# Rebalancing the front end: interleaved norm and transpose drains, a shared low-part split for xr, and gate-branch products moved into an earlier recurrent unit

A Trainium2 kernel in raw Bass, reviewed for correctness before it was run.

## The reference

~~~python
import jax, jax.numpy as jnp
from jax import lax
import numpy as np
D_MODEL = 1024
BATCH = 1
SEQ = 256
DEPTH = 1
DEC_BATCH = 1
DEC_SEQ = 512
PAST_LEN = 128
D_REC = 512
N_REC_HEADS = 8
REC_HEAD = D_REC // N_REC_HEADS
CONV_W = 4
CONV_LEFT = 2
LRU_C = 8.0
D_SGU = 512
N_SGU_HEADS = 8
SGU_HEAD = D_SGU // N_SGU_HEADS
CHUNK = 128
D_MIX = D_REC + D_SGU
D_IN = 2 * D_REC + 2 * D_SGU
N_GROUPS = 4
N_EXP_PER_GROUP = 4
N_EXPERTS = N_GROUPS * N_EXP_PER_GROUP
TOP_K = 2
D_EXPERT = 512
D_PLE = 256
EPS = 1e-6
kernel_name = "hymba_style_rglru_sgu_hiermoe_encoder"
def rms_norm(x, g):
    xf = x.astype(jnp.float32)
    y = xf * lax.rsqrt(jnp.mean(xf * xf, axis=-1, keepdims=True) + EPS)
    return (y * g.astype(jnp.float32)).astype(x.dtype)
def layer_norm(x, g, b):
    xf = x.astype(jnp.float32)
    mu = jnp.mean(xf, axis=-1, keepdims=True)
    xc = xf - mu
    var = jnp.mean(xc * xc, axis=-1, keepdims=True)
    y = xc * lax.rsqrt(var + EPS) * g.astype(jnp.float32) + b.astype(jnp.float32)
    return y.astype(x.dtype)
def centred_depthwise_conv(x, w, b):
    s = x.shape[1]
    xp = jnp.pad(x, ((0, 0), (CONV_LEFT, CONV_W - 1 - CONV_LEFT), (0, 0)))
    return sum(xp[:, k:k + s] * w[k] for k in range(CONV_W)) + b
def _lru_combine(left, right):
    a_l, h_l = left
    a_r, h_r = right
    return a_l * a_r, a_r * h_l + h_r
def rg_lru_direction(x, w_a, b_a, w_x, b_x, lam, reverse):
    bsz, s, _ = x.shape
    xh = x.reshape(bsz, s, N_REC_HEADS, REC_HEAD)
    r = jax.nn.sigmoid(jnp.einsum('bshi,hij->bshj', xh, w_a).reshape(bsz, s, D_REC) + b_a)
    i = jax.nn.sigmoid(jnp.einsum('bshi,hij->bshj', xh, w_x).reshape(bsz, s, D_REC) + b_x)
    log_a = -LRU_C * r * jax.nn.softplus(-lam.astype(jnp.float32))
    a = jnp.exp(log_a)
    mult = jnp.sqrt(-jnp.expm1(2.0 * log_a))
    _, h = lax.associative_scan(_lru_combine, (a, mult * (i * x)), axis=1, reverse=reverse)
    return h
def recurrent_group(xr, gr, conv_w, conv_b, w_a, b_a, w_x, b_x, lam):
    xc = centred_depthwise_conv(xr, conv_w, conv_b).astype(jnp.float32)
    h = (rg_lru_direction(xc, w_a[0], b_a[0], w_x[0], b_x[0], lam[0], False)
         + rg_lru_direction(xc, w_a[1], b_a[1], w_x[1], b_x[1], lam[1], True))
    return h.astype(xr.dtype) * jax.nn.gelu(gr)
def spatial_gating_group(u, v, ln_g, ln_b, w_s, b_s):
    bsz, s, _ = v.shape
    vn = layer_norm(v, ln_g, ln_b).reshape(bsz, s // CHUNK, CHUNK, N_SGU_HEADS, SGU_HEAD)
    mixed = jnp.einsum('hts,bnshc->bnthc', w_s, vn) + b_s.T[:, :, None]
    return u * mixed.reshape(bsz, s, D_SGU)
def hierarchical_moe(n, w_rg, b_rg, w_re, b_re, w1, w3, w2):
    bsz, s, d = n.shape
    t = n.reshape(bsz * s, d)
    g_prob = jax.nn.softmax((t @ w_rg).astype(jnp.float32) + b_rg.astype(jnp.float32), axis=-1)
    g_top, g_idx = lax.top_k(g_prob, 1)
    e_logits = ((t @ w_re).astype(jnp.float32) + b_re.astype(jnp.float32)).reshape(-1, N_GROUPS, N_EXP_PER_GROUP)
    e_logits = jnp.take_along_axis(e_logits, g_idx[:, :, None], axis=1)[:, 0]
    e_top, e_idx = lax.top_k(jax.nn.softmax(e_logits, axis=-1), TOP_K)
    weights = g_top * (e_top / jnp.sum(e_top, axis=-1, keepdims=True))
    expert_id = g_idx * N_EXP_PER_GROUP + e_idx
    gate = jnp.einsum('mk,mke->me', weights,
                      jax.nn.one_hot(expert_id, N_EXPERTS, dtype=jnp.float32)).astype(n.dtype)
    out = jnp.zeros_like(t)
    for e in range(N_EXPERTS):
        hdn = jax.nn.silu(t @ w1[e]) * (t @ w3[e])
        out = out + gate[:, e:e + 1] * (hdn @ w2[e])
    return out.reshape(bsz, s, d)
def encoder_trunk(x, p, W):
    h = x
    for l in range(DEPTH):
        n = rms_norm(h, W['g_mix'][l])
        z = n @ W['w_in'][l]
        xr, gr, zu, zv = jnp.split(z, [D_REC, 2 * D_REC, 2 * D_REC + D_SGU], axis=-1)
        y_rec = recurrent_group(xr, gr, W['conv_w'][l], W['conv_b'][l], W['lru_w_a'][l], W['lru_b_a'][l],
                                W['lru_w_x'][l], W['lru_b_x'][l], W['lru_lambda'][l])
        y_sgu = spatial_gating_group(jax.nn.gelu(zu), jax.nn.gelu(zv), W['sgu_ln_g'][l], W['sgu_ln_b'][l],
                                     W['sgu_w_s'][l], W['sgu_b_s'][l])
        merged = jnp.concatenate([rms_norm(y_rec, W['g_rec_out'][l]), rms_norm(y_sgu, W['g_sgu_out'][l])], axis=-1)
        h = h + merged @ W['w_out'][l]
        h = h + hierarchical_moe(rms_norm(h, W['g_ffn'][l]), W['w_router_group'][l], W['b_router_group'][l],
                                 W['w_router_expert'][l], W['b_router_expert'][l],
                                 W['w_exp_gate'][l], W['w_exp_up'][l], W['w_exp_down'][l])
        gate = jax.nn.sigmoid(rms_norm(h, W['g_ple'][l]) @ W['w_ple_gate'][l])
        h = h + gate * (p[l] @ W['w_ple_proj'][l])
    return rms_norm(h, W['g_final'])
def setup_inputs(seed: int = 0) -> dict:
    key = jax.random.key(seed)
    ks = jax.random.split(key, 40)
    f32 = jnp.float32
    def nrm(i, shape, scale):
        return scale * jax.random.normal(ks[i], shape, f32)
    def gain(i, shape):
        return 1.0 + 0.1 * jax.random.normal(ks[i], shape, f32)
    u = jax.random.uniform(ks[10], (DEPTH, 2, D_REC), f32, minval=0.9, maxval=0.999)
    s = u ** (1.0 / LRU_C)
    lru_lambda = jnp.log(s) - jnp.log1p(-s)
    return {
        "x_prompt": nrm(0, (BATCH, SEQ, D_MODEL), 1.0),
        "x_sample": nrm(1, (DEC_BATCH, DEC_SEQ, D_MODEL), 1.0),
        "p_prompt": nrm(2, (DEPTH, BATCH, SEQ, D_PLE), 1.0),
        "p_sample": nrm(3, (DEPTH, DEC_BATCH, DEC_SEQ, D_PLE), 1.0),
        "g_mix": gain(4, (DEPTH, D_MODEL)),
        "w_in": nrm(5, (DEPTH, D_MODEL, D_IN), D_MODEL ** -0.5),
        "conv_w": nrm(6, (DEPTH, CONV_W, D_REC), CONV_W ** -0.5),
        "conv_b": nrm(7, (DEPTH, D_REC), 0.02),
        "lru_w_a": nrm(8, (DEPTH, 2, N_REC_HEADS, REC_HEAD, REC_HEAD), REC_HEAD ** -0.5),
        "lru_b_a": nrm(9, (DEPTH, 2, D_REC), 0.1),
        "lru_w_x": nrm(11, (DEPTH, 2, N_REC_HEADS, REC_HEAD, REC_HEAD), REC_HEAD ** -0.5),
        "lru_b_x": nrm(12, (DEPTH, 2, D_REC), 0.1),
        "lru_lambda": lru_lambda,
        "sgu_ln_g": gain(13, (DEPTH, D_SGU)),
        "sgu_ln_b": nrm(14, (DEPTH, D_SGU), 0.02),
        "sgu_w_s": nrm(15, (DEPTH, N_SGU_HEADS, CHUNK, CHUNK), CHUNK ** -0.5),
        "sgu_b_s": gain(16, (DEPTH, N_SGU_HEADS, CHUNK)),
        "g_rec_out": gain(17, (DEPTH, D_REC)),
        "g_sgu_out": gain(18, (DEPTH, D_SGU)),
        "w_out": nrm(19, (DEPTH, D_MIX, D_MODEL), D_MIX ** -0.5),
        "g_ffn": gain(20, (DEPTH, D_MODEL)),
        "w_router_group": nrm(21, (DEPTH, D_MODEL, N_GROUPS), D_MODEL ** -0.5),
        "b_router_group": nrm(22, (DEPTH, N_GROUPS), 0.01),
        "w_router_expert": nrm(23, (DEPTH, D_MODEL, N_EXPERTS), D_MODEL ** -0.5),
        "b_router_expert": nrm(24, (DEPTH, N_EXPERTS), 0.01),
        "w_exp_gate": nrm(25, (DEPTH, N_EXPERTS, D_MODEL, D_EXPERT), D_MODEL ** -0.5),
        "w_exp_up": nrm(26, (DEPTH, N_EXPERTS, D_MODEL, D_EXPERT), D_MODEL ** -0.5),
        "w_exp_down": nrm(27, (DEPTH, N_EXPERTS, D_EXPERT, D_MODEL), D_EXPERT ** -0.5),
        "g_ple": gain(28, (DEPTH, D_MODEL)),
        "w_ple_gate": nrm(29, (DEPTH, D_MODEL, D_MODEL), D_MODEL ** -0.5),
        "w_ple_proj": nrm(30, (DEPTH, D_PLE, D_MODEL), D_PLE ** -0.5),
        "g_final": gain(31, (D_MODEL,)),
    }
def reference(x_prompt, x_sample, p_prompt, p_sample, g_mix, w_in, conv_w, conv_b, lru_w_a, lru_b_a,
              lru_w_x, lru_b_x, lru_lambda, sgu_ln_g, sgu_ln_b, sgu_w_s, sgu_b_s, g_rec_out, g_sgu_out,
              w_out, g_ffn, w_router_group, b_router_group, w_router_expert, b_router_expert,
              w_exp_gate, w_exp_up, w_exp_down, g_ple, w_ple_gate, w_ple_proj, g_final):
    W = {
        'g_mix': g_mix, 'w_in': w_in, 'conv_w': conv_w, 'conv_b': conv_b,
        'lru_w_a': lru_w_a, 'lru_b_a': lru_b_a, 'lru_w_x': lru_w_x, 'lru_b_x': lru_b_x,
        'lru_lambda': lru_lambda, 'sgu_ln_g': sgu_ln_g, 'sgu_ln_b': sgu_ln_b,
        'sgu_w_s': sgu_w_s, 'sgu_b_s': sgu_b_s, 'g_rec_out': g_rec_out, 'g_sgu_out': g_sgu_out,
        'w_out': w_out, 'g_ffn': g_ffn, 'w_router_group': w_router_group,
        'b_router_group': b_router_group, 'w_router_expert': w_router_expert,
        'b_router_expert': b_router_expert, 'w_exp_gate': w_exp_gate, 'w_exp_up': w_exp_up,
        'w_exp_down': w_exp_down, 'g_ple': g_ple, 'w_ple_gate': w_ple_gate,
        'w_ple_proj': w_ple_proj, 'g_final': g_final,
    }
    y_prompt = encoder_trunk(x_prompt, p_prompt, W)
    y_sample = encoder_trunk(x_sample, p_sample, W)
    return (y_prompt, y_sample)
_drawn_inputs = setup_inputs
def setup_inputs(seed=0):
    import zlib
    import numpy as np
    out = dict(_drawn_inputs(seed))
    spreads = {}
    factors = {'lru_b_a': 2.974,
     'sgu_ln_b': 3.462,
     'b_router_group': 3.594,
     'b_router_expert': 15.054,
     'g_ple': 4.012}
    for name, (base, spread) in spreads.items():
        noise = np.random.default_rng([zlib.crc32(name.encode()), seed]).standard_normal(out[name].shape)
        drawn = base * np.exp(spread * noise) if base else spread * noise
        out[name] = __import__('jax').numpy.asarray(drawn.astype(out[name].dtype))
    for name, factor in factors.items():
        out[name] = (out[name] * factor).astype(out[name].dtype)
    return out
~~~

## The kernel before

This version passed the check below.

Parts that the change does not touch are left out, as marked.

~~~python
from contextlib import ExitStack
import concourse.bass as bass
from concourse import mybir
F32 = mybir.dt.float32
F32R = mybir.dt.float32r
BF16 = mybir.dt.bfloat16
I32 = mybir.dt.int32
ALU = mybir.AluOpType
ACT = mybir.ActivationFunctionType
AX = mybir.AxisListType
P = 128
D = 1024
KD = D // P
NPROMPT, NSAMPLE = 256, 512
NTOK = NPROMPT + NSAMPLE
NT = NTOK // P
SEGS = [(0, NPROMPT), (NPROMPT, NSAMPLE)]
DR = 512
C4 = DR // P
NH = 8
HD = DR // NH
NG, NEG = 4, 4
NE = NG * NEG
DE = 512
F4 = DE // P
DPLE = 256
EPS = 1e-6
CAP = 160
CAP2 = CAP - P
MAX_OVER = 2 * NTOK // CAP
NROUND = NE + MAX_OVER
NSLOT = NROUND * CAP
CLASSES = (64, 80, 96, 112, 128, 144, 160)
NYG = 8
MASKED = -3.0e38
CONV_W, CONV_B, B_A, B_X, LAM, G_REC, G_SGU, B_S = 0, 16, 20, 28, 36, 44, 48, 52
NPAR = 60
def hybrid_encoder_kernel(nc, x_prompt, x_sample, p_prompt, p_sample, g_mix, w_in, conv_w, conv_b, lru_w_a,
# ... lines 39 to 42 left out
    n2_dram = nc.dram_tensor("n2_scratch", (NTOK, D), F32, kind="Internal").ap()
    y_dram = nc.dram_tensor("y_scratch", (NSLOT, D), F32, kind="Internal").ap()
# ... lines 45 to 47 left out
    with ExitStack() as ctx:
        def sb(name, shape, dt=F32):
            return ctx.enter_context(nc.sbuf_tensor(name, shape, dt))
        def sem(name):
            return ctx.enter_context(nc.semaphore(name))
# ... lines 53 to 79 left out
        SPLIT = {"xr": (0, 1), "v": (2, 3), "u": (4, 0), "gr": (1, 2), "wo0": (3, 4), "wo1": (0, 1)}
# ... lines 81 to 83 left out
        u_tm = regN[:, NT * DR:2 * NT * DR].rearrange("p (i d) -> p i d", i=NT)
        gr = regN[:, 0:C4 * NTOK].rearrange("p (c t) -> p c t", c=C4)
        TR, TI, A0, TT, HF = (regR[:, j * NTOK:(j + 1) * NTOK] for j in range(5))
        xc = regX[:, :].rearrange("p (c t) -> p c t", c=C4)
# ... lines 88 to 138 left out
        bank = [ctx.enter_context(nc.psum_tensor(f"bank{b}", [P, 512], F32)) for b in range(8)]
        x_in = [sem(f"x_in{i}") for i in range(NT)]
        ring_in = [sem(f"ring_in{s}") for s in range(6)]
        par_in = sem("par_in")
# ... lines 143 to 168 left out
        t_full, t_drained = sem("t_full"), sem("t_drained")
        gu_full, silu_done, hid_done = sem("gu_full"), sem("silu_done"), sem("hid_done")
        ylo_full, yhi_full = sem("ylo_full"), sem("yhi_full")
        tlo_full, thi_full = sem("tlo_full"), sem("thi_full")
        ylo_drained, yhi_drained = sem("ylo_drained"), sem("yhi_drained")
        y_stored = [sem("y_stored0"), sem("y_stored1")]
        yg_in = [sem(f"yg_in{b}") for b in range(NYG)]
        p_in = sem("p_in")
        moe_added = sem("moe_added")
        gF_in, pgm_done = sem("gF_in"), sem("pgm_done")
        fin_sumsq, fin_rstd, fin_norm = sem("fin_sumsq"), sem("fin_rstd"), sem("fin_norm")
        stored = sem("stored")
        groups = [(f"nT{i}{j}", "dve") for i in range(NT) for j in range(2)]
        groups += [("par", "dve")]
        groups += [(f"xr{c}{s}", "dve") for c in range(C4) for s in range(2)]
        groups += [(f"wsT{j}", "act") for j in range(2)]
        fillers = [[f"v{2 * j + a}" for a in range(2)] for j in range(3)]
        fillers += [[f"u{2 * j + a}" for a in range(2)] for j in range(3)]
        fillers += [[f"mix{hh}" for hh in range(NH)], [f"gr{c}{s}" for c in range(C4) for s in range(2)]]
        for unit in range(8):
            groups += [(f"gate{unit}{g}{s}", "act") for g in range(2) for s in range(2)]
            groups += [(x, "dve" if x[:3] == "mix" else "act") for x in fillers[unit]]
        groups += [(f"ysT{c}{s}", "dve") for c in range(C4) for s in range(2)]
        first_half = [("s", i) for i in range(4)] + [("ssq", 0)] + [("r", i) for i in range(4)]
        first_half += [(g, i) for i in range(4, NT) for g in "sr"]
        groups += [("ssq" if g == "ssq" else f"out{i}0{g}", "dve") for g, i in first_half]
        pT_groups = [(f"pT{k}{s}", "act" if s else "dve") for k in range(2) for s in range(2)]
        for i in range(NT + 2):
            if i < NT:
                groups += [(f"out{i}1{g}", "dve") for g in "sr"]
            if i == NT:
                groups += pT_groups
            if 1 <= i <= NT:
                groups += [(f"n2T{i - 1}{j}", "act" if j else "dve") for j in range(2)]
            if i >= 2:
                groups += [(f"route{i - 2}", "dve")]
        groups += [("rank", "dve")]
# ... lines 206 to 210 left out
        NGROUP = len(groups)
# ... lines 212 to 224 left out
        drainer = dict(allgroups)
        def ps(name):
            return bank[number[name] % 8]
        def wait_full(eng, name):
            eng.wait_ge(filled, number[name] + 1)
        def wait_drained(eng, name):
            eng.wait_ge(act_drained if drainer[name] == "act" else dve_drained, drain_count[name])
        def wait_bank(pe, name):
            n = number[name]
            if n >= 8 and not NGROUP <= n < NGROUP + 8:
                wait_drained(pe, allgroups[n - 8][0])
        class Chain:
            def __init__(self, eng, s):
                self.eng, self.sem, self.n = eng, s, 0
            def link(self, ins):
                self.n += 1
                ins.then_inc(self.sem, 1)
                self.eng.wait_ge(self.sem, self.n)
        ssum, rstd = tiny(6 * 3), tiny(6 * 3)
        fsum, frstd = tiny(6), tiny(6)
        bn, mv, lvar, lrstd = tiny(6 * NT), tiny(2 * NT), tiny(NT), tiny(NT)
# ... lines 246 to 263 left out
        work = [regR[:, j * 160:j * 160 + NT * NE] for j in range(10)]
        oh1, oh2, chose, prefix, rank, slotm, lt = (w.rearrange("p (i e) -> p i e", i=NT) for w in work[:7])
        pick = work[7].rearrange("p (i e) -> p i e", i=NT)
        choseb = sb("choseb", [P, NT * NE], BF16)
        nexp, over, incl, excl, base = (tiny(NE) for _ in range(5))
        oq = regR[:, 1600:1600 + 4 * NE].rearrange("p (q e) -> p q e", q=4)
        ojn = regR[:, 1700:1700 + MAX_OVER * NE].rearrange("p (j e) -> p j e", j=MAX_OVER)
        oj2 = regR[:, 1900:1900 + MAX_OVER * NE].rearrange("p (j e) -> p j e", j=MAX_OVER)
        jexp, jfirst, jcnt = (tiny(MAX_OVER) for _ in range(3))
        T_NUM, T_EXP, T_COUNT = 0, 1, 16
        def yg(n):
            b = n % NYG
            return ring[:, 4 + b // 4, (b % 4) * D:(b % 4 + 1) * D]
        def moe_slots(par):
            return (1, 2, 3) if par == 0 else (4, 5, 0)
        QW = 1024
        def split_high(act, unit):
            lo, hi = SPLIT[unit]
            act.wait_ge(ring_in[lo], 32 if unit == "wo1" else 16)
            for q in range(4):
                c = slice(q * QW, (q + 1) * QW)
                nc.scalar.activation(ringR[:, hi, c], ring[:, lo, c], ACT.Copy).then_inc(hi_ready[unit], 1)
        def split_low(eng, engine, unit):
            lo, hi = SPLIT[unit]
            for q in range(4):
                c = slice(q * QW, (q + 1) * QW)
                eng.wait_ge(hi_ready[unit], q + 1)
                engine.tensor_tensor(ringR[:, lo, c], ring[:, lo, c], ringR[:, hi, c].bitcast(F32), ALU.subtract).then_inc(lo_ready[unit], 1)
        def both_parts(unit):
            return tuple(ringR[:, s, :].rearrange("p (k n) -> p k n", k=KD) for s in reversed(SPLIT[unit]))
        block = ctx.enter_context(nc.Block())
        @block.sync
        def _(sp):
            for i in range(NT):
                sp.dma_start(h[:, i, :], token_rows(x_prompt, x_sample, i)).then_inc(x_in[i], 16)
                if i == 0:
                    sp.dma_start(gB[:], g_mix[0].partition_broadcast(P)).then_inc(gB_in, 16)
            def load_in(s, col):
                sp.dma_start(slot3(s), w_in[:, col:col + DR].rearrange("(k p) n -> p k n", p=P)).then_inc(ring_in[s], 16)
            rows = lambda w, pat, **kw: w.rearrange(pat, **kw)
            for at_row, src in ((CONV_W, rows(conv_w, "k (c p) -> (k c) p", p=P)), (CONV_B, rows(conv_b, "o (c p) -> (o c) p", p=P)),
                                (B_A, rows(lru_b_a, "d (c p) -> (d c) p", p=P)), (B_X, rows(lru_b_x, "d (c p) -> (d c) p", p=P)),
                                (LAM, rows(lru_lambda, "d (c p) -> (d c) p", p=P)), (G_REC, rows(g_rec_out, "o (c p) -> (o c) p", p=P)),
# ... lines 307 to 324 left out
            sp.dma_start(br[:, NG:], b_router_expert[0].partition_broadcast(P)).then_inc(wr_in, 16)
            wait_full(sp, f"xr{C4 - 1}1")
            load_in(1, DR)
            sp.wait_ge(consts, 16)
# ... lines 329 to 339 left out
            for j, (s, last) in enumerate(((3, "v5"), (0, "u5"))):
                wait_full(sp, last)
                sp.dma_start(slot3(s), w_out[:, j * 512:(j + 1) * 512].rearrange("(k p) n -> p k n", p=P)).then_inc(ring_in[s], 16)
            wait_full(sp, f"gr{C4 - 1}1")
            for i in range(NT):
                sp.dma_start(h[:, i, :], token_rows(x_prompt, x_sample, i)).then_inc(x_in[i], 16)
            def load_weights(s, src, e, waits):
                for sm, value in waits:
# ... lines 348 to 386 left out
            sp.wait_ge(stored, 16 * NT)
        @block.gpsimd
        def _(pool):
            nc.gpsimd.memset(wbd, 0.0).then_inc(consts, 1)
            nc.gpsimd.memset(zeros[:], 0.0).then_inc(consts, 1)
            nc.gpsimd.memset(ident[:], 0.0).then_inc(consts, 1)
            nc.gpsimd.memset(tri[:], 1.0).then_inc(consts, 1)
            pool.wait_ge(consts, 4)
            nc.gpsimd.affine_select(out=ident[:], in_=ident[:], compare_op=ALU.not_equal, fill=1.0, base=0,
                                    pattern=[[-1, P]], channel_multiplier=1).then_inc(consts, 1)
            nc.gpsimd.affine_select(out=tri[:], in_=tri[:], compare_op=ALU.is_gt, fill=0.0, base=0,
                                    pattern=[[1, P]], channel_multiplier=-1).then_inc(consts, 1)
            nc.gpsimd.memset(ones[:], 1.0).then_inc(consts, 1)
            nc.gpsimd.memset(onesb[:], 1.0).then_inc(consts, 1)
            nc.gpsimd.memset(nhalf, -0.5).then_inc(consts, 1)
            nc.gpsimd.memset(rankm[:, NE:NE + 2, :], -1.0).then_inc(consts, 1)
            nc.gpsimd.iota(iota[:], pattern=[[1, CAP]], base=0, channel_multiplier=0,
                           allow_small_or_imprecise_dtypes=True).then_inc(consts, 1)
            nc.gpsimd.iota(iota16[:], pattern=[[1, NE]], base=0, channel_multiplier=0,
                           allow_small_or_imprecise_dtypes=True).then_inc(consts, 1)
            nc.gpsimd.iota(iotaj, pattern=[[1, MAX_OVER]], base=0, channel_multiplier=0,
                           allow_small_or_imprecise_dtypes=True).then_inc(consts, 1)
            nc.gpsimd.iota(tokid[:, :, 0:1], pattern=[[0, NT], [0, 1]], base=0, channel_multiplier=1,
                           allow_small_or_imprecise_dtypes=True).then_inc(consts, 1)
            nc.gpsimd.iota(tokid[:, :, 1:2], pattern=[[P, NT], [0, 1]], base=0, channel_multiplier=0,
                           allow_small_or_imprecise_dtypes=True).then_inc(consts, 1)
            nc.gpsimd.iota(iota4[:], pattern=[[1, 4]], base=-4, channel_multiplier=0,
                           allow_small_or_imprecise_dtypes=True).then_inc(consts, 1)
            ch = Chain(pool, pool_seq)
            pool.wait_ge(consts, 16)
            def rstd_of(src, dst, n, scale, out_sem):
                ch.link(nc.gpsimd.tensor_scalar(src, src, scale, EPS, ALU.mult, ALU.add))
                nc.gpsimd.tensor_tensor(dst, src, nhalf[:, 0:n], ALU.pow).then_inc(out_sem, 1)
            def norm_rstd(k, tiles=range(NT)):
                for i in tiles:
                    pool.wait_ge(sumsq_done, k * NT + i + 1)
                    a = k * NT + i
                    rstd_of(ssum[:, a:a + 1], rstd[:, a:a + 1], 1, 1.0 / D, rstd_done)
            norm_rstd(0)
            split_low(pool, nc.gpsimd, "v")
            split_low(pool, nc.gpsimd, "u")
            for i in range(NT):
                pool.wait_ge(ln_var, i + 1)
                ch.link(nc.gpsimd.tensor_scalar(lvar[:, i:i + 1], mv[:, 2 * i + 1:2 * i + 2], 1.0, EPS, ALU.mult, ALU.add))
                nc.gpsimd.tensor_tensor(lrstd[:, i:i + 1], lvar[:, i:i + 1], nhalf[:, 0:1], ALU.pow).then_inc(ln_rstd, 1)
            split_low(pool, nc.gpsimd, "gr")
            pool.wait_ge(us_sq, NT)
            rstd_of(usum, urstd, NT, 1.0 / DR, us_rstd)
            split_low(pool, nc.gpsimd, "wo0")
            wait_drained(pool, "ssq")
            rstd_of(rsum, rrstd, NT, 1.0 / DR, rr_rstd)
            norm_rstd(1)
            pool.wait_ge(n2_stored, 16 * NT)
            def gather(r, par, ids_at):
                pool.wait_ge(ids_ready, 2 * (ids_at + 1))
                pool.sem_inc(gather_go, 1)
                nc.gpsimd.indirect_dma_start(moe["xg", par], None, n2_dram,
                                             bass.IndirectOffsetOnAxis(ap=idsi[:, par, 0:1], axis=0)).then_inc(gathered[par], 16)
                nc.gpsimd.indirect_dma_start(moe["xg2", par], None, n2_dram,
                                             bass.IndirectOffsetOnAxis(ap=idsi[0:CAP2, par, 1:2], axis=0)).then_inc(gathered[par], 16)
            wait_full(pool, f"route{NT - 1}")
            gather(0, 0, 0)
            gather(1, 1, 1)
            with pool.Fori(1, NE // 2 + 1) as i:
                for par in range(2):
                    r = 2 * i + par
                    pool.wait_ge(t_full, 3 * (r - 1))
                    gather(r, par, r)
            more = pool.value_load(table[0:1, T_NUM:T_NUM + 1], min_val=0, max_val=MAX_OVER)
            with pool.If(more > 0):
                with pool.Fori(0, more) as j:
                    pool.wait_ge(t_full, 3 * (NE + 1 + j))
                    gather(NE + j, 0, NE + 2 + j)
            pool.wait_ge(yhi_full, NE + more)
            pool.wait_ge(thi_full, NE + more)
            pool.wait_ge(y_stored[0], 32 * (NE // 2 + more))
            pool.wait_ge(y_stored[1], 32 * (NE // 2))
            pool.sem_inc(gather_go, 1)
            for i in range(NT):
                for a in range(2):
                    n = 2 * i + a
                    if n >= NYG:
                        pool.wait_ge(moe_added, n - NYG + 1)
                    nc.gpsimd.indirect_dma_start(yg(n), None, y_dram,
                                                 bass.IndirectOffsetOnAxis(ap=slots[:, a, i:i + 1], axis=0)).then_inc(yg_in[n % NYG], 16)
                if i >= NYG // 2 - 1:
                    norm_rstd(2, [i - NYG // 2 + 1])
            for i in range(NT + 1):
                if NT - NYG // 2 + 1 <= i + 2 < NT:
                    norm_rstd(2, [i + 2])
                if i >= 1:
                    pool.wait_ge(fin_sumsq, i)
                    rstd_of(fsum[:, i - 1:i], frstd[:, i - 1:i], 1, 1.0 / D, fin_rstd)
        @block.tensor
        def _(pe):
            pe.wait_ge(consts, 16)
            def transposes(name, parts):
                wait_bank(pe, name)
                at = 0
                for src, n in parts:
                    q = nc.tensor.transpose(ps(name)[:src.shape[1], at:at + n], src, ident[0:n, 0:n])
                    at += n
                q.then_inc(filled, 1)
# ... lines 490 to 502 left out
            def n_tile(k, i):
                return nT_hi[:, k, i, :], nT_lo[:, k, i, :]
            def norm_transposes(prefix, k, tiles=range(NT)):
                for i in tiles:
                    pe.wait_ge(norm_done, k * NT + i + 1)
                    for j in range(2):
                        transposes(f"{prefix}{i}{j}", [(ntok[:, i, (4 * j + a) * P:(4 * j + a + 1) * P], P) for a in range(4)])
            norm_transposes("nT", 0)
            pe.wait_ge(par_in, 16 * 8)
            transposes("par", [(par_rows[:, :], NPAR)])
            for i in range(NT):
                for j in range(2):
                    wait_drained(pe, f"nT{i}{j}")
            pe.wait_ge(lo_ready["xr"], 4)
            def channel_major(unit, c, s):
                t0, n = SEGS[s]
                name = f"{unit}{c}{s}"
                w = both_parts(unit)
                product3(name, ps(name)[:, 0:n], [([x[:, k, c * P:(c + 1) * P] for x in w], n_cols(k, t0 // P, n // P)) for k in range(KD)])
            for c in range(C4):
                for s in range(2):
                    channel_major("xr", c, s)
            pe.wait_ge(ws_in, 16)
            for j in range(2):
                transposes(f"wsT{j}", [(w_s[:, 4 * j + a, :], P) for a in range(4)])
            def filler(name):
# ... lines 529 to 539 left out
                else:
                    pe.wait_ge(lo_ready["gr"], 4)
                    channel_major("gr", int(name[2]), int(name[3]))
            for unit in range(8):
                c, d = unit // 2, unit % 2
                wait_drained(pe, f"xr{c}1")
                if unit == 0:
                    pe.wait_ge(wbd_in, 16 * 8)
# ... lines 548 to 554 left out
            for c in range(C4):
                for s, tiles in enumerate(((0, 1, 2, 3), (4, 5))):
                    if c == 0:
                        pe.wait_ge(us_scaled, tiles[-1] + 1)
                    transposes(f"ysT{c}{s}", [(u_tm[:, i, c * P:(c + 1) * P], P) for i in tiles])
            def out_product(i, j, g):
# ... lines 561 to 727 left out
            def embed(i):
                for j in range(2):
                    name = f"pp{i}{j}"
                    product(name, ps(name)[:, :], [(pT[:, k, i * P:(i + 1) * P], ring[:, 3, k * D + j * 512:k * D + (j + 1) * 512]) for k in range(2)])
            for i in range(NT - 2):
                embed(i)
            for sl in (1, 2):
                pe.wait_ge(ring_in[sl], 16 * (1 + NE // 2 + more + 1))
            for i in range(NT + 1):
                if i < NT:
                    norm_transposes("n3T", 2, [i])
                if i < 2:
                    embed(NT - 2 + i)
                if i >= 1:
                    for j in range(2):
                        wait_drained(pe, f"n3T{i - 1}{j}")
                    for j in range(2):
                        name = f"pg{i - 1}{j}"
                        product(name, ps(name)[:, :], [(nT[:, k, (i - 1) * P:i * P], slot3((1, 2)[j])[:, k, :]) for k in range(KD)])
        @block.scalar
        def _(act):
            ch = Chain(act, act_seq)
            def sumsq(i, dst, ready, value, done=sumsq_done):
                act.wait_ge(ready, value)
                nc.scalar.activation(ntok[:, i, :], h[:, i, :], ACT.Square, accum_out=dst).then_inc(done, 1)
            def drain(name, out, func=ACT.Identity, view=None, **kw):
                wait_full(act, name)
                nc.scalar.activation(out, ps(name)[:, 0:out.free_size()] if view is None else view, func, **kw).then_inc(act_drained, 1)
            def drain_norm(prefix, tiles=range(NT)):
                for i in tiles:
                    name = f"{prefix}{i}1"
                    drain(name, nT[:, 4:8, i * P:(i + 1) * P], view=ps(name)[:, :].rearrange("p (k t) -> p k t", k=4))
            for i in range(NT):
                sumsq(i, ssum[:, i:i + 1], x_in[i], 16)
            for i in range(NT):
                for j in range(2):
                    name = f"nT{i}{j}"
                    wait_full(act, name)
                    nc.scalar.activation(nT_hi[:, 4 * j:4 * j + 4, i, :], ps(name)[:, :].rearrange("p (k t) -> p k t", k=4),
                                         ACT.Copy).then_inc(nT_high, 1)
            split_high(act, "xr")
            act.wait_ge(halves_ready, 1)
            nc.scalar.activation(lexp, lab, ACT.Exp, scale=-1.0).then_inc(exp_lam, 1)
            act.wait_ge(norm_done, NT)
            act.dma_start(gB[:], g_ffn[0].partition_broadcast(P)).then_inc(gB_in, 16)
            split_high(act, "v")
            for j in range(2):
                name = f"wsT{j}"
                drain(name, wsT[:, 4 * j:4 * j + 4, :], view=ps(name)[:, :].rearrange("p (h t) -> p h t", h=4))
            split_high(act, "u")
            def fill(name):
                if name[0] == "v":
                    drain(name, v_tm[:, int(name[1]), :], ACT.Gelu_apprx_tanh)
                elif name[0] == "u":
                    drain(name, u_tm[:, int(name[1]), :], ACT.Gelu_apprx_tanh)
                elif name[:2] == "gr":
                    t0, n = SEGS[int(name[3])]
                    wait_full(act, "mix7")
                    drain(name, gr[:, int(name[2]), t0:t0 + n], ACT.Gelu_apprx_tanh)
            for unit in range(8):
                c, d = unit // 2, unit % 2
                col = d * C4 + c
                if unit == 0:
                    act.wait_ge(decay_ready, 1)
                else:
                    act.wait_ge(scan_part, 2 * unit)
                    if unit >= 2:
                        act.wait_ge(rec_sum, unit // 2)
                for g, dst in enumerate((TR, TI)):
                    for s, (t0, n) in enumerate(SEGS):
                        drain(f"gate{unit}{g}{s}", dst[:, t0:t0 + n], ACT.Tanh, scale=0.5, bias=hb[:, g * 8 + col:g * 8 + col + 1])
                act.wait_ge(act_drained, drain_count[f"gate{unit}01"])
                nc.scalar.activation(A0, TR, ACT.Exp, scale=c4[:, col:col + 1], bias=c4[:, col:col + 1]).then_inc(rec_exp, 1)
                nc.scalar.activation(TT, TR, ACT.Tanh, scale=c2[:, col:col + 1], bias=c2[:, col:col + 1]).then_inc(rec_exp, 1)
                def root():
                    act.wait_ge(rec_m2, unit + 1)
                    nc.scalar.activation(TR, TR, ACT.Sqrt, scale=0.25).then_inc(rec_mult, 1)
                if unit == 3:
                    split_high(act, "gr")
                if unit == 7:
                    root()
                for name in fillers[unit]:
                    fill(name)
                if unit < 7:
                    root()
                if unit == 6:
                    for i in range(NT):
                        act.wait_ge(dve_drained, drain_count["mix7"])
                        nc.scalar.activation(v_tm[:, i, :], u_tm[:, i, :], ACT.Square, accum_out=usum[:, i:i + 1]).then_inc(us_sq, 1)
                        act.wait_ge(us_sq, i + 1)
                    split_high(act, "wo0")
            for c in range(C4):
                for s, (t0, n) in enumerate(((0, 512), (512, 256))):
                    name = f"ysT{c}{s}"
                    wait_full(act, name)
                    nc.scalar.activation(ys_hi[:, c, t0:t0 + n], ps(name)[:, 0:n], ACT.Copy,
                                         scale=chan[:, G_SGU + c:G_SGU + c + 1]).then_inc(ys_high, 1)
            for c in range(C4):
                act.wait_ge(rec_y, c + 1)
                nc.scalar.activation(gr[:, c, :], xc[:, c, :], ACT.Square).then_inc(rec_sq, 1)
            for c in range(C4):
                nc.scalar.activation(xc_hi[:, c, :], xc[:, c, :], ACT.Copy, scale=chan[:, G_REC + c:G_REC + c + 1]).then_inc(rec_high, 1)
            split_high(act, "wo1")
            wait_full(act, "ssq")
            for i in range(NT + 1):
                if i < NT:
                    sumsq(i, ssum[:, NT + i:NT + i + 1], dve_drained, drain_count[f"out{i}1r"])
                if i == NT:
                    for k in range(2):
                        drain(f"pT{k}1", pT[:, k, 512:768])
                if i >= 1:
                    act.wait_ge(norm_done, NT + i)
                    act.dma_start(n2_dram[(i - 1) * P:i * P, :], ntok[:, i - 1, :]).then_inc(n2_stored, 16)
                    name = f"n2T{i - 1}1"
                    drain(name, n2T_buf[:, (i - 1) % 2, 4:8, :], view=ps(name)[:, :].rearrange("p (k t) -> p k t", k=4))
            act.dma_start(gB[:], g_ple[0].partition_broadcast(P)).then_inc(gB_in, 16)
            act.wait_ge(route_max, 1)
# ... lines 845 to 894 left out
            def take_embed(i):
                for j in range(2):
                    drain(f"pp{i}{j}", pp_sb[2 * i + j])
            for i in range(NT - 2):
                take_embed(i)
# ... lines 900 to 902 left out
            for i in range(-2, NT + 1):
                if 0 <= i < NT:
                    drain_norm("n3T", [i])
                if 0 <= i < 2:
                    take_embed(NT - 2 + i)
                if i + 2 < NT:
                    sumsq(i + 2, ssum[:, 2 * NT + i + 2:2 * NT + i + 3], moe_added, 2 * (i + 3))
                if i < 1:
                    continue
                for j in range(2):
# ... lines 913 to 916 left out
                    wait_full(act, name)
                    nc.scalar.activation(sig[:, n % 2, :], ps(name)[:, :], ACT.Sigmoid).then_inc(act_drained, 1)
                sumsq(i - 1, fsum[:, i - 1:i], h_ready, 2 * i, fin_sumsq)
        @block.vector
        def _(dve):
            ch = Chain(dve, dve_seq)
            link = ch.link
            V = nc.vector
            def drain(name, make):
                wait_full(dve, name)
                make(ps(name)).then_inc(dve_drained, 1)
            def normalise(k, i, gain_loads, src, scale):
                dve.wait_ge(rstd_done, k * NT + i + 1)
                dve.wait_ge(gB_in, 16 * gain_loads)
                V.scalar_tensor_tensor(out=ntok[:, i, :], in0=h[:, i, :], scalar=scale[:, src:src + 1], in1=gB[:],
                                       op0=ALU.mult, op1=ALU.mult).then_inc(norm_done, 1)
            def drain_norm(prefix, tiles=range(NT)):
                for i in tiles:
                    drain(f"{prefix}{i}0", lambda b, i=i: V.tensor_copy(nT[:, 0:4, i * P:(i + 1) * P], b[:, :].rearrange("p (k t) -> p k t", k=4)))
            def low_nT(i):
                for j in range(2):
                    dve.wait_ge(nT_high, 2 * i + j + 1)
                    drain(f"nT{i}{j}", lambda b: V.tensor_tensor(nT_lo[:, 4 * j:4 * j + 4, i, :], b[:, :].rearrange("p (k t) -> p k t", k=4),
                                                                 nT_hi[:, 4 * j:4 * j + 4, i, :].bitcast(F32), ALU.subtract))
            for i in range(NT):
                normalise(0, i, 1, i, rstd)
                if i:
                    low_nT(i - 1)
            low_nT(NT - 1)
            split_low(dve, V, "xr")
            drain("par", lambda b: V.tensor_copy(chan[:, :], b[:, 0:NPAR]))
            dve.wait_ge(dve_drained, drain_count["par"])
            link(V.tensor_scalar(nlam, chan[:, LAM:LAM + 8], -1.0, None, ALU.mult))
            V.tensor_tensor(lab, chan[:, LAM:LAM + 8], nlam, ALU.max).then_inc(halves_ready, 1)
            link(V.tensor_scalar(hb, chan[:, B_A:B_A + 16], 0.5, None, ALU.mult))
            for c in range(C4):
                if c == 1:
                    dve.wait_ge(exp_lam, 1)
                    link(V.tensor_scalar(lden, lexp, 2.0, None, ALU.add))
                    link(V.reciprocal(lden, lden))
                    link(V.tensor_tensor(ls, lexp, lden, ALU.mult))
                    link(V.tensor_tensor(ls2, ls, ls, ALU.mult))
                    link(V.tensor_scalar(lpoly, ls2, 1.0 / 15, 1.0 / 13, ALU.mult, ALU.add))
                    for n in (11, 9, 7, 5, 3, 1):
                        link(V.tensor_tensor(lpoly, lpoly, ls2, ALU.mult))
                        link(V.tensor_scalar(lpoly, lpoly, 1.0 / n, None, ALU.add))
                    link(V.scalar_tensor_tensor(out=lpoly, in0=lpoly, scalar=2.0, in1=ls, op0=ALU.mult, op1=ALU.mult))
                    link(V.scalar_tensor_tensor(out=sp, in0=nlam, scalar=0.0, in1=lpoly, op0=ALU.max, op1=ALU.add))
                    link(V.tensor_scalar(c4, sp, -4.0, None, ALU.mult))
                    V.tensor_scalar(c2, sp, 2.0, None, ALU.mult).then_inc(decay_ready, 1)
                for s, (t0, n) in enumerate(SEGS):
                    name = f"xr{c}{s}"
                    wait_full(dve, name)
                    x = ps(name)
                    tap = lambda k: chan[:, CONV_W + k * C4 + c:CONV_W + k * C4 + c + 1]
                    o = xc[:, c, t0:t0 + n]
# ... lines 973 to 977 left out
            def fill(name):
                if name[0] == "v":
# ... lines 980 to 988 left out
                    V.tensor_tensor(v, v, ln_b, ALU.add).then_inc(v_ready, 1)
                elif name[:3] == "mix":
                    hh = int(name[3])
                    if hh == 0:
                        dve.wait_ge(act_drained, drain_count["u5"])
                    uu = u_tm[:, :, hh * HD:(hh + 1) * HD]
                    drain(name, lambda b: V.scalar_tensor_tensor(out=uu, in0=b[:, 0:NT * HD].rearrange("p (i c) -> p i c", i=NT),
                                                                 scalar=chan[:, B_S + hh:B_S + hh + 1], in1=uu, op0=ALU.add, op1=ALU.mult))
            for unit in range(8):
                c, d = unit // 2, unit % 2
# ... lines 999 to 1003 left out
                V.scalar_tensor_tensor(out=TR, in0=A0, scalar=1.0, in1=TT, op0=ALU.add, op1=ALU.mult).then_inc(rec_m2, 1)
                for name in fillers[unit]:
                    fill(name)
                dve.wait_ge(rec_mult, unit + 1)
# ... lines 1008 to 1022 left out
            for c in range(C4):
                for s, (t0, n) in enumerate(((0, 512), (512, 256))):
                    dve.wait_ge(ys_high, 2 * c + s + 1)
                    drain(f"ysT{c}{s}", lambda b: V.scalar_tensor_tensor(out=ys_lo[:, c, t0:t0 + n], in0=b[:, 0:n], scalar=chan[:, G_SGU + c:G_SGU + c + 1],
                                                                         in1=ys_hi[:, c, t0:t0 + n].bitcast(F32), op0=ALU.mult, op1=ALU.subtract))
            for c in range(C4):
                dve.wait_ge(rec_sum, c + 1)
                dve.wait_ge(act_drained, drain_count[f"gr{c}1"])
                V.tensor_tensor(xc[:, c, :], xc[:, c, :], gr[:, c, :], ALU.mult).then_inc(rec_y, 1)
            for c in range(C4):
                dve.wait_ge(rec_high, c + 1)
                V.scalar_tensor_tensor(out=xc_lo[:, c, :], in0=xc[:, c, :], scalar=chan[:, G_REC + c:G_REC + c + 1],
                                       in1=xc_hi[:, c, :].bitcast(F32), op0=ALU.mult, op1=ALU.subtract).then_inc(rec_g, 1)
            def add_out(i, j, g):
                hs = h[:, i, j * 512:(j + 1) * 512]
                name = f"out{i}{j}{g}"
                if g == "r":
                    drain(name, lambda b: V.scalar_tensor_tensor(out=hs, in0=b[:, :], scalar=rrstd[:, i:i + 1], in1=hs, op0=ALU.mult, op1=ALU.add))
                else:
                    drain(name, lambda b: V.tensor_tensor(hs, b[:, :], hs, ALU.add))
                dve.wait_ge(dve_drained, drain_count[name])
            for n, (g, i) in enumerate(first_half):
                if g == "ssq":
                    drain("ssq", lambda b: V.tensor_copy(rsum, b[:, 0:NT]))
                    dve.wait_ge(rr_rstd, 1)
                    continue
                if n < 4 or i >= 4:
                    dve.wait_ge(x_in[i], 32)
                add_out(i, 0, g)
                if n == 8:
# ... lines 1053 to 1119 left out
            link(V.tensor_copy(rank, ranks))
            V.tensor_copy(nexp, ps("rank")[:, NT * NE:(NT + 1) * NE]).then_inc(dve_drained, 1)
            take_ids(0, 0, None)
            make_onehot(1, 1, iota[:])
# ... lines 1124 to 1239 left out
_INS = ["x_prompt", "x_sample", "p_prompt", "p_sample", "g_mix", "w_in", "conv_w", "conv_b", "lru_w_a", "lru_b_a",
# ... lines 1241 to 1243 left out
_SQUEEZE = {"x_prompt": 1, "x_sample": 1, "p_prompt": 2, "p_sample": 2, "w_in": 1, "conv_w": 1, "lru_w_a": 1,
# ... lines 1245 to 1247 left out
def kernel(**inputs):
# ... lines 1249 to 1254 left out
    for name in _INS:
# ... lines 1256 to 1258 left out
        args.append(nc.dram_tensor(f"in_{name}", a.shape, _mybir.dt.from_np(a.dtype), kind="ExternalInput").ap())
    for name, n in (("y_prompt", NPROMPT), ("y_sample", NSAMPLE)):
        args.append(nc.dram_tensor(name, (n, D), F32, kind="ExternalOutput").ap())
# ... lines 1262 to 1265 left out
~~~

## The change

The change shortens the stretch from the first norm to the end of the recurrent units by filling idle engine time. ScalarE interleaves the high-part drains of the transposed tokens with the sums of squares, and VectorE trails by two tiles. One quarter of the `xr` low-part subtraction goes to GpSimd. Four of the eight `gr` products move from unit 7 into unit 6 behind the `mix` products, with the square root issued ahead of the fillers in both units.

~~~diff
--- before.py
+++ after.py
@@ -183,9 +183,10 @@
         groups += [(f"xr{c}{s}", "dve") for c in range(C4) for s in range(2)]
         groups += [(f"wsT{j}", "act") for j in range(2)]
         fillers = [[f"v{2 * j + a}" for a in range(2)] for j in range(3)]
         fillers += [[f"u{2 * j + a}" for a in range(2)] for j in range(3)]
-        fillers += [[f"mix{hh}" for hh in range(NH)], [f"gr{c}{s}" for c in range(C4) for s in range(2)]]
+        gates_right = [f"gr{c}{s}" for c in range(C4) for s in range(2)]
+        fillers += [[f"mix{hh}" for hh in range(NH)] + gates_right[:4], gates_right[4:]]
         for unit in range(8):
             groups += [(f"gate{unit}{g}{s}", "act") for g in range(2) for s in range(2)]
             groups += [(x, "dve" if x[:3] == "mix" else "act") for x in fillers[unit]]
         groups += [(f"ysT{c}{s}", "dve") for c in range(C4) for s in range(2)]
@@ -282,11 +283,11 @@
             act.wait_ge(ring_in[lo], 32 if unit == "wo1" else 16)
             for q in range(4):
                 c = slice(q * QW, (q + 1) * QW)
                 nc.scalar.activation(ringR[:, hi, c], ring[:, lo, c], ACT.Copy).then_inc(hi_ready[unit], 1)
-        def split_low(eng, engine, unit):
+        def split_low(eng, engine, unit, quarters=range(4)):
             lo, hi = SPLIT[unit]
-            for q in range(4):
+            for q in quarters:
                 c = slice(q * QW, (q + 1) * QW)
                 eng.wait_ge(hi_ready[unit], q + 1)
                 engine.tensor_tensor(ringR[:, lo, c], ring[:, lo, c], ringR[:, hi, c].bitcast(F32), ALU.subtract).then_inc(lo_ready[unit], 1)
         def both_parts(unit):
@@ -422,8 +423,9 @@
                     pool.wait_ge(sumsq_done, k * NT + i + 1)
                     a = k * NT + i
                     rstd_of(ssum[:, a:a + 1], rstd[:, a:a + 1], 1, 1.0 / D, rstd_done)
             norm_rstd(0)
+            split_low(pool, nc.gpsimd, "xr", (2,))
             split_low(pool, nc.gpsimd, "v")
             split_low(pool, nc.gpsimd, "u")
             for i in range(NT):
                 pool.wait_ge(ln_var, i + 1)
@@ -752,20 +754,23 @@
                 nc.scalar.activation(ntok[:, i, :], h[:, i, :], ACT.Square, accum_out=dst).then_inc(done, 1)
             def drain(name, out, func=ACT.Identity, view=None, **kw):
                 wait_full(act, name)
                 nc.scalar.activation(out, ps(name)[:, 0:out.free_size()] if view is None else view, func, **kw).then_inc(act_drained, 1)
-            def drain_norm(prefix, tiles=range(NT)):
-                for i in tiles:
-                    name = f"{prefix}{i}1"
-                    drain(name, nT[:, 4:8, i * P:(i + 1) * P], view=ps(name)[:, :].rearrange("p (k t) -> p k t", k=4))
-            for i in range(NT):
-                sumsq(i, ssum[:, i:i + 1], x_in[i], 16)
-            for i in range(NT):
+            def high_nT(i):
                 for j in range(2):
                     name = f"nT{i}{j}"
                     wait_full(act, name)
                     nc.scalar.activation(nT_hi[:, 4 * j:4 * j + 4, i, :], ps(name)[:, :].rearrange("p (k t) -> p k t", k=4),
                                          ACT.Copy).then_inc(nT_high, 1)
+            def drain_norm(prefix, tiles=range(NT)):
+                for i in tiles:
+                    name = f"{prefix}{i}1"
+                    drain(name, nT[:, 4:8, i * P:(i + 1) * P], view=ps(name)[:, :].rearrange("p (k t) -> p k t", k=4))
+            for i in range(NT + 2):
+                if i < NT:
+                    sumsq(i, ssum[:, i:i + 1], x_in[i], 16)
+                if i >= 2:
+                    high_nT(i - 2)
             split_high(act, "xr")
             act.wait_ge(halves_ready, 1)
             nc.scalar.activation(lexp, lab, ACT.Exp, scale=-1.0).then_inc(exp_lam, 1)
             act.wait_ge(norm_done, NT)
@@ -803,13 +808,13 @@
                     act.wait_ge(rec_m2, unit + 1)
                     nc.scalar.activation(TR, TR, ACT.Sqrt, scale=0.25).then_inc(rec_mult, 1)
                 if unit == 3:
                     split_high(act, "gr")
-                if unit == 7:
+                if unit >= 6:
                     root()
                 for name in fillers[unit]:
                     fill(name)
-                if unit < 7:
+                if unit < 6:
                     root()
                 if unit == 6:
                     for i in range(NT):
                         act.wait_ge(dve_drained, drain_count["mix7"])
@@ -939,12 +944,13 @@
                     drain(f"nT{i}{j}", lambda b: V.tensor_tensor(nT_lo[:, 4 * j:4 * j + 4, i, :], b[:, :].rearrange("p (k t) -> p k t", k=4),
                                                                  nT_hi[:, 4 * j:4 * j + 4, i, :].bitcast(F32), ALU.subtract))
             for i in range(NT):
                 normalise(0, i, 1, i, rstd)
-                if i:
-                    low_nT(i - 1)
+                if i >= 2:
+                    low_nT(i - 2)
+            low_nT(NT - 2)
             low_nT(NT - 1)
-            split_low(dve, V, "xr")
+            split_low(dve, V, "xr", (0, 1, 3))
             drain("par", lambda b: V.tensor_copy(chan[:, :], b[:, 0:NPAR]))
             dve.wait_ge(dve_drained, drain_count["par"])
             link(V.tensor_scalar(nlam, chan[:, LAM:LAM + 8], -1.0, None, ALU.mult))
             V.tensor_tensor(lab, chan[:, LAM:LAM + 8], nlam, ALU.max).then_inc(halves_ready, 1)
~~~

## The check

The check is the build for the chip, then a run in the instruction-level simulator with its race detector on. The run must end, and the outputs must be finite and agree with the reference within bounds. The ways it can end:

A. it passes
B. a data race: two accesses to the same memory (SBUF, PSUM or DRAM) that nothing orders, a PSUM bank conflict among them
C. a semaphore race: a wait that different increments can meet, or an increment or clear that is not ordered with a wait and can change what the wait sees
D. deadlock or hang: instructions wait on each other for ever, whether the build finds the cycle, the simulator stops, or the run times out
E. NaN or inf turns up in an output or on the way
F. wrong values: finite, but they differ from the reference by more than the check allows
G. a read of memory that was never written or still holds another tile's data, or an access out of bounds
H. the build refuses the kernel: no space, an operand or instruction that the hardware rules do not allow, or a check of the builder such as low-precision accumulation
I. the chip stops the program with an error

## The review, before the run

**Front-end interleave.** ScalarE now runs `sumsq(i)` and then `high_nT(i - 2)`. VectorE runs `normalise(i)` and then `low_nT(i - 2)`.
- `normalise(3)` follows `low_nT(0)`, which needs `nT_high` ≥ 2 from `high_nT(0)`. That needs only tile 0 transposed, so there is no cycle.
- `nT40` is group 8 and needs `nT00` drained. `low_nT(0)` does this right after `normalise(2)`, and `sumsq(2)` precedes `high_nT(0)` on ScalarE.
- The tail drains tiles 4 and 5 in order, so `drain_count` still matches.
- ScalarE and VectorE read one bank in turn through `nT_high`. `sumsq(i)` writes only its own `ntok` tile and its own column of `ssum`.

**Shared `xr` split.** GpSimd takes quarter 2 and VectorE takes 0, 1 and 3, on disjoint columns. The visible reader waits `lo_ready["xr"], 4`, the full total, so no subset of increments meets it. GpSimd waits `hi_ready` ≥ 3 after `norm_rstd(0)`, and ScalarE reaches that split without needing GpSimd again. Safe.

**Group order and banks.** Unit 6 is now gate6 (4), mix0–7, gr00, gr01, gr10, gr11. Unit 7 is gate7 (4), then gr20–gr31. Let mix0 be m.
- gr00 = m+8 waits for mix0, and gr11 = m+11 waits for mix3.
- gate700 = m+12 waits for mix4, and gr20 = m+16 waits for gr00.
- ScalarE drains in group order. VectorE drains the mixes before it waits for `rec_mult`, and `root()` needs only `rec_m2`, which is produced before the fillers. There is no deadlock.
- `lo_ready["gr"]` comes from GpSimd before it waits for `us_sq`, so that chain also closes.

**Storage of `gr` in unit 6: least trust.** `gr = regN[:, 0:C4 * NTOK]` is columns 0–3071, and `u_tm` starts at `NT * DR` = 3072. The definition of `v_tm` is left out. However, the `gr` filler waits `wait_full(act, "mix7")`, and the mix products read `v_tm`. That wait makes sense only if `v_tm` is the same first half of `regN`.

After the fillers of unit 6, ScalarE still runs `nc.scalar.activation(v_tm[:, i, :], u_tm[:, i, :], ACT.Square, accum_out=...)` with `v_tm` as throwaway output. Formerly all `gr` drains came in unit 7, after these squares. Now gr00–gr11 fill columns 0–1535 first. Squares i = 0, 1, 2 then write columns 0–511, 512–1023 and 1024–1535 over them.

What orders the two writes? Only `act.wait_ge(dve_drained, drain_count["mix7"])` stands between the last `gr` drain and square 0, and it counts VectorE drains. ScalarE never waits for `act_drained` of gr00–gr11 before the squares. The bank chain gives nothing either, because gr10 and gr11 depend on mix2 and mix3.

The previous order put `act.wait_ge(us_sq, i + 1)` after each square. Its evident use is the reverse overlap, squares before `gr`, on the same engine. The code elsewhere also guards same-engine overlaps explicitly, for example with `Chain.link` and the `act_drained` wait before Exp. The new pair is therefore two unordered writes to the same SBUF bytes.

If the detector accepts program order for two ScalarE writes, the run goes on and the values are wrong. `xc * gr` for c = 0 and 1 would multiply by u² instead of gelu(gr). That is half of the recurrent channels, far beyond any tolerance. VectorE's later read is ordered behind the squares through `us_sq`, `us_rstd` and `us_scaled`, so the reader would raise no separate race. Either way the check does not pass if the alias holds.

**Numerics, shapes, initialisation.** The arithmetic is unchanged, the quarter slices still cover 4 × 1024 columns, and the squares and gelu give finite data. No new tiles or operand forms appear, so a build refusal is unlikely.

Chances: A 4%, B 55%, C 2%, D 2%, E 1%, F 34%, G 1%, H 1%, I 0%.

Forecast: B

## The result

The version failed with a data race.

~~~text
RaceCondition: Single-core race (core 0)
WRITE(regN_55) without proper synchronization with prior op WRITE(regN_55) which is Activation instruction #100, but this WRITE is only synchronized with Activation instructions through #98.
Prior Instruction I-5555 : ACT Activation wait:S[filled]>=72 out=[dt.float32@regN_55_set:[[6144, 128], [1, 256]]] in=[dt.float32@bank7_set:[[512, 128], [1, 256]], 0, 1, 0] func=ActivationFunctionType.Gelu_apprx_tanh  update:S[act_drained]++1
Current Instruction I-5566 : ACT Activation wait:S[dve_drained]>=29 out=[dt.float32@regN_55_set:[[6144, 128], [1, 512]], dt.float32@small_set+125:[[400, 128], [1, 1]]] in=[dt.float32@regN_55_set+3072:[[6144, 128], [1, 512]], 0, 1, 0] func=ActivationFunctionType.Square  update:S[us_sq]++1
~~~

## The repair

A later version passed the same check. Against the failing version:

~~~diff
--- before.py
+++ after.py
@@ -810,21 +810,22 @@
                 if unit == 3:
                     split_high(act, "gr")
                 if unit >= 6:
                     root()
                 for name in fillers[unit]:
                     fill(name)
                 if unit < 6:
                     root()
                 if unit == 6:
+                    act.wait_ge(zeroed, 16 * 4)
                     for i in range(NT):
                         act.wait_ge(dve_drained, drain_count["mix7"])
-                        nc.scalar.activation(v_tm[:, i, :], u_tm[:, i, :], ACT.Square, accum_out=usum[:, i:i + 1]).then_inc(us_sq, 1)
+                        nc.scalar.activation(zeros[:, :], u_tm[:, i, :], ACT.Square, accum_out=usum[:, i:i + 1]).then_inc(us_sq, 1)
                         act.wait_ge(us_sq, i + 1)
                     split_high(act, "wo0")
             for c in range(C4):
                 for s, (t0, n) in enumerate(((0, 512), (512, 256))):
                     name = f"ysT{c}{s}"
                     wait_full(act, name)
                     nc.scalar.activation(ys_hi[:, c, t0:t0 + n], ps(name)[:, 0:n], ACT.Copy,
                                          scale=chan[:, G_SGU + c:G_SGU + c + 1]).then_inc(ys_high, 1)
             for c in range(C4):
~~~

## Why

**The lines.** The change puts `gates_right[:4]`, which is gr00, gr01, gr10 and gr11, behind the `mix` groups in the fillers of unit 6. At the end of that unit ScalarE still runs `nc.scalar.activation(v_tm[:, i, :], u_tm[:, i, :], ACT.Square, accum_out=usum[:, i:i + 1])`. The squares need only `usum`; `v_tm` is throwaway output. The tool shows the Square writing `regN_55` at offset 0, the same start as `gr = regN[:, 0:C4 * NTOK]`. So `v_tm` and `gr` share those columns.

Before the change every `gr` drain came in unit 7, after the squares, so the throwaway output touched nothing live. Now the four gelu results are stored first and the squares land on them.

**Matching the message.** The groups run nT 0–11, par 12, xr 13–20 and wsT 21–22. Units 0–5 take six each, 23–58. Then come gate6 at 59–62 and mix at 63–70, so gr00 is 71. That gives `filled >= 72` and bank 71 % 8 = 7, as printed for the prior instruction. It writes columns 0–255.

The current instruction reads offset 3072, which is `u_tm` tile 0, and writes columns 0–511. Its wait `dve_drained >= 29` is 12 + 1 + 8 + 8, or `drain_count["mix7"]`.

**Why #98.** Counting ScalarE's printed instructions from 1, its `gB` DMA included, gives Exp of unit 6 as #97, Tanh as #98, Sqrt as #99 and gr00 as #100. The order known to the Square comes through VectorE. VectorE waits for `rec_exp`, raised by #98, before the `rec_m2` instruction, and the mix drains follow it. VectorE waits for `rec_mult` from the Sqrt only after those drains. So mix7 carries knowledge of ScalarE up to #98 and no further. This numbering is an inference, but it fits both printed numbers. No wait on `act_drained` covers gr00 before the square.

**More than a missing wait.** gr00–gr11 fill columns 0–1535, and squares 0, 1 and 2 cover exactly that range. VectorE multiplies by `gr` only after its ysT drains. Those wait for `ys_high`, which ScalarE raises after the squares. With the writes in program order, half of the gated recurrent channels would be multiplied by squares of `u_tm`, which by then holds the mixed product, instead of gelu(gr). An added wait for `act_drained` of gr11 before the squares would probably quiet this message and leave those wrong values (not run).

**The repair.** Writing the squares to `zeros[:, :]` is the cure: the overlap is gone, and both the race and the lost gelu values go with it. The existing `act.wait_ge(us_sq, i + 1)` now orders the six writes to that one tile.

The line `act.wait_ge(zeroed, 16 * 4)` guards the new target. A count of 16 per transfer suggests four DMAs that read `zeros`, which must finish before it is overwritten. Where `zeroed` is raised is left out, so that reading is an inference. No run separates the two lines.

Nothing else in the change is altered by the repair, and that version passed. The front-end interleave, the split of `xr` and the earlier root therefore stand as they were.

## On a chip

Yes: ScalarE's queue is strict FIFO according to the Trainium skill's "PSUM — Partial Sum Buffer" page, so the squares would be expected to overwrite the four gelu results before VectorE reads them, giving finite wrong outputs. This rests on that page, the code and the addresses in the tool message; no chip was run.

## The review in hindsight

The review was right in letter and cause. The deciding step was to ask why the `gr` filler has `wait_full(act, "mix7")`. From that it inferred that `v_tm`, whose definition is left out, lies under `gr`; the tool's offset 0 confirms it. It then listed columns 0–1535 against squares 0–2 and saw that `drain_count["mix7"]` counts VectorE drains only.

Its remark that program order alone would yield wrong values also agrees with the code (not run), and it is a reason to move the output, as the repair does, rather than only add a wait between the two writes. One support was weaker than it needed to be. It ordered VectorE's later read through `us_scaled`, whose producing lines are left out, while the printed `ys_high` waits already show that order.

## What to carry to other kernels

When work is moved earlier on an engine, list every read and write, on any engine, between its new place and its old one, throwaway outputs of accumulating instructions included, and compare the byte ranges of all views of the same buffer. Find the exact semaphore that orders each overlapping pair, and follow how far a wait on another engine really reaches back. If a later write destroys a value still to be read, give it another target, wait for that target's earlier readers and writers first, and check that nothing later needs the target's old contents: a wait between the two writes orders them but does not save the value.
